# A change to a kernel

A Trainium2 kernel in raw Bass. Each change is traced through the code before it is run; then its result is given, and at the end why.

## The inputs

From the reference program:

~~~python
D_MODEL = 1024
BATCH = 1
SEQ = 256
DEPTH = 1
HEAD_DIM = 64
FOX_HEADS = 8
NSA_HEADS = 8
NSA_GROUPS = 2
NSA_HPG = NSA_HEADS // NSA_GROUPS
BRANCH_WIDTH = 512
N_BRANCH = 2
N_NSA_BRANCH = 3
ROPE_DIM = HEAD_DIM // 4
ROPE_THETA = 500000.0
Q_BLOCK = 128
CMP_LEN = 32
CMP_STRIDE = 16
CMP_HIDDEN = 2 * HEAD_DIM
SLC_LEN = 64
SLC_TOP = 16
WINDOW = 512
FORGET_BIAS_INIT = 4.0
FORCED_SCORE = 1e9
NEG_INF = -1e30
PEER_HEADS = 8
N_KEYS = 128
N_EXPERTS = N_KEYS * N_KEYS
PEER_QDIM = 256
PEER_TOPK = 16
PEER_CHUNK = 128
RMS_EPS = 1e-6
KV_WIDTH = NSA_GROUPS * HEAD_DIM
IN_SPLITS = (BRANCH_WIDTH, BRANCH_WIDTH, BRANCH_WIDTH, FOX_HEADS, BRANCH_WIDTH,
             KV_WIDTH, KV_WIDTH, KV_WIDTH, KV_WIDTH, KV_WIDTH, KV_WIDTH,
             NSA_HEADS * N_NSA_BRANCH, N_BRANCH * D_MODEL)
D_IN = sum(IN_SPLITS)
DELTA_HEAD_DIM = 128
DELTA_WIDTH = D_MODEL // 2
N_DELTA_HEADS = DELTA_WIDTH // DELTA_HEAD_DIM
SHORT_CONV = 5
CHUNK = 64
POOL_WINDOWS = (2, 4, 8, 16)
def setup_inputs(seed=0):
    out = dict(first_inputs(seed))
    for name, value in second_inputs(seed + 1).items():
        if name != "x":
            out[name + "_2"] = value
    return out
def setup_inputs(seed=0):
    import zlib
    import numpy as np
    out = dict(_drawn_inputs(seed))
    spreads = {}
    factors = {'norm_mix': 4.918,
     'fox_f_bias': 16.986,
     'nsa_cmp_pos': 7.747,
     'norm_ffn': 17.191,
     'norm_mix_w_2': 3.113,
     'head_norm_w_2': 5.809,
     'pool_scale_2': 4.03,
     'norm_ffn_w_2': 4.252,
     'norm_final_w_2': 8.081}
    for name, (base, spread) in spreads.items():
        noise = np.random.default_rng([zlib.crc32(name.encode()), seed]).standard_normal(out[name].shape)
        drawn = base * np.exp(spread * noise) if base else spread * noise
        out[name] = __import__('jax').numpy.asarray(drawn.astype(out[name].dtype))
    for name, factor in factors.items():
        out[name] = (out[name] * factor).astype(out[name].dtype)
    return out
~~~

## The kernel

This version passes the check below. Parts that the changes do not touch are left out, as marked.

~~~python
import concourse.bass as bass
from concourse import mybir
from contextlib import ExitStack
F32 = mybir.dt.float32
F32R = mybir.dt.float32r
U32 = mybir.dt.uint32
ALU = mybir.AluOpType
ACT = mybir.ActivationFunctionType
AX = mybir.AxisListType
P = 128
D = 1024
KB = D // P
S = 256
NT = S // P
# ... lines 15 to 20 left out
TOPK = 16
# ... lines 22 to 28 left out
    def __init__(self, eng, sem, n=0):
        self.eng, self.sem, self.n = eng, sem, n
# ... lines 31 to 58 left out
def build_kernel(nc, A, out):
    ctx = ExitStack()
    with ctx:
        def sb(stack, name, shape, dt=F32):
            return stack.enter_context(nc.sbuf_tensor(name, shape, dt))
        stage_sems = []
        def lasting_sem(name):
            return ctx.enter_context(nc.semaphore(name))
        def sem(name):
            stage_sems.append(nc.alloc_semaphore(name))
            return stage_sems[-1]
# ... lines 70 to 74 left out
        ident = sb(ctx, "ident", [P, P])
        h = sb(ctx, "h", [P, NT, D])
        gains = sb(ctx, "gains", [P, 4, KB])
        ss = sb(ctx, "ss", [P, 4])
        ps = ctx.enter_context(nc.psum_tensor("ps", [P, 8, BANK], F32))
        arena = sb(ctx, "arena", [P, NKEYS * S])
        hT = sb(ctx, "hT", [P, KB, S])
# ... lines 82 to 97 left out
        T.nc, T.A, T.ctx, T.sb, T.sem, T.link, T.ps = nc, A, ctx, sb, sem, link, ps
        T.chain_act, T.chain_dve = chain_act, chain_dve
        T.ident, T.h, T.gains, T.ss = ident, h, gains, ss
        T.out, T.arena = out, arena
        T.ring1_tile = ring1_tile
        T.ring1, T.ring2_sems, T.ring3_sems = ring1, ring2_sems, ring3_sems
        def stream1(g):
            return A["stream1"][g]
        T.stream1 = stream1
        def stream2(g):
            return A["stream2"][g]
        T.stream2 = stream2
        x_loaded = sem("x_loaded")
        with nc.Block() as block:
            @block.sync
            def _(sync):
                sync.dma_start(h[:, :, :], A["x"].rearrange("(t p) d -> p t d", p=P)).then_inc(x_loaded, 16)
                for g in range(RING1):
                    ring1.issue(sync, g, stream1(g))
            @block.scalar
            def _(act):
# ... lines 119 to 124 stand in the diff
        second = Carve(arena[:, RING2 * PW:])
        T.utok, T.pool_m, T.qkv = second(2, NT, 256), second(NT, 4, S), second(12, S)
        T.z = arena[:, 14 * PW:14 * PW + DHEADS * S].rearrange("p (h s) -> p h s", h=DHEADS)
        T.split_stack = ExitStack()
        split_tiles(T, T.split_stack, "first")
        mixer1(T)
        merge_and_peer(T)
        first.close()
        next_block()
        second_block(T)
def split_tiles(T, stack, name):
    r = lambda n, shape: stack.enter_context(T.nc.sbuf_tensor(f"{name}_{n}", [P, *shape], F32R))
    T.parts = r("h_parts", (2, KB, S))
    T.w_parts = r("w_parts", (2, 2, HW))
def front(T, name, gain, ring, g0, groups, small, refill, xs=None, late_gates=None):
# ... lines 140 to 146 stand in the diff
    per = 2 if ring is T.ring1 else 1
    n_split = sum(g[1] for g in groups if g[0] == "F")
    stack = ExitStack()
    if xs is None:
        xs = T.sb(stack, f"{name}_xs", [P, NT, D])
    def pieces_of(eng, body):
        done = 0
        for mode, pieces, dst, func in groups:
            loops = (pieces - 1) // 4 if per == 2 and pieces >= 8 else 0
            if loops:
                with eng.Fori(0, loops) as i:
# ... lines 158 to 160 left out
                body((mode, dst, func), p, done + p, 0)
            done += pieces
    def raw(u):
        if per == 2:
            return ring.piece(g0 + u).rearrange("p (k c) -> p k c", k=KB)
        return ring.piece(g0 + u // 2).rearrange("p (k c) -> p k c", k=KB)[:, :, (u % 2) * P:(u % 2 + 1) * P]
    parts_of = lambda u: [T.w_parts[:, u % 2, a, :].rearrange("p (k c) -> p k c", k=KB) for a in range(2)]
    with nc.Block() as block:
        @block.sync
        def _(sync):
# ... lines 171 to 178 stand in the diff
                ring.arrived(act, g0 + (u if per == 2 else u // 2), i)
                if u >= 2:
                    act.wait_ge(unit_done, i * 8 + (u - 1))
                nc.scalar.activation(parts_of(u)[0], raw(u), ACT.Copy).then_inc(w_high, 1)
            if n_split:
                split_high(0, 0)
# ... lines 185 to 196 stand in the diff
                if n + 1 < n_split:
                    split_high(2 * n + 2, i)
                    split_high(2 * n + 3, i)
                if mode == "F":
                    act.wait_ge(unit_done, i * 8 + 2 * (n + 1))
                else:
                    act.wait_ge(ring.used, g0 + per * (n + 1))
                nc.scalar.activation(dst[:, i * 4 + p, :], ps[:, n % 4, :], func).then_inc(bank_free, 1)
            pieces_of(act, body)
            if late_gates:
                late_gates[0](act, 0)
                late_gates[0](act, 1)
        @block.gpsimd
        def _(pool):
            if late_gates:
                late_gates[1](pool, 0)
                late_gates[1](pool, 1)
# ... lines 214 to 219 stand in the diff
            link(nc.vector.reciprocal(ss[:, 2:4], ss[:, 2:4]))
            for t in range(NT):
                nc.vector.tensor_scalar(xs[:, t, :], h[:, t, :], ss[:, 2 + t:3 + t], None, ALU.mult).then_inc(scaled, 1)
            def split_low(u, i):
# ... lines 224 to 233 stand in the diff
                                            ALU.subtract).then_inc(h_low, 1)
            def body(group, p, n, i):
                if n + 1 < n_split:
                    split_low(2 * n + 2, i)
                    split_low(2 * n + 3, i)
            pieces_of(dve, body)
        @block.tensor
        def _(pe):
            pe.wait_ge(scaled, NT)
            for b in range(TB):
                for kk in range(2):
                    for t in range(NT):
                        k = 2 * b + kk
# ... lines 247 to 258 stand in the diff
                        u = 2 * n + half
# ... lines 260 to 265 stand in the diff
                                if k == 0 and m == 0 and (per == 2 or half == 1):
                                    last.then_inc(ring.used, 1)
                        last.then_inc(unit_done, 1)
                        continue
                    if per == 2:
                        ring.arrived(pe, g, i)
                        w = raw(2 * n + half)
                        for t in range(NT):
                            at = t * S + half * P
                            for k in range(KB):
                                last = nc.tensor.matmul(ps[:, bank, at:at + P], hT[:, k, t * P:(t + 1) * P], w[:, k, :],
                                                        start=(k == 0), stop=(k == KB - 1))
                        last.then_inc(ring.used, 1)
                    else:
# ... lines 280 to 282 left out
                        for k in range(KB):
                            last = nc.tensor.matmul(ps[:, bank, half * S:(half + 1) * S], hT[:, k, half * P:(half + 1) * P],
# ... lines 285 to 298 left out
def mixer1(T):
    nc, A, ps, sem = T.nc, T.A, T.ps, T.sem
    stack = ExitStack()
    sb = lambda name, shape: T.sb(stack, name, shape)
    h, hT, ident, ring = T.h, T.hT, T.ident, T.ring1
# ... lines 304 to 326 left out
    def small(pe, done):
        pe.wait_ge(mix_consts, 16 * len(loads))
        for k in range(KB):
            nc.tensor.matmul(ps[:, 4, 0:S], small_w[:, k, 0:P], hT[:, k, :], start=(k == 0), stop=(k == KB - 1))
        for t in range(NT):
            for k in range(KB):
                last = nc.tensor.matmul(ps[:, 5, t * 24:(t + 1) * 24], hT[:, k, t * P:(t + 1) * P],
# ... lines 334 to 349 left out
    front(T, "mix", 0, ring, 0, [("F", 9, pieces(proj, 0, 9), ACT.Copy),
                                 ("T", 3, vdst, ACT.Copy)], small, refill, xs=T.arena[:, 20 * D:22 * D].rearrange("p (t d) -> p t d", t=NT), late_gates=(gate_split_high, gate_split_low))
# ... lines 352 to 385 left out
    with nc.Block() as block:
# ... lines 387 to 395 left out
        def _(pe):
# ... lines 397 to 431 left out
            for j in range(2):
                pe.wait_ge(hsum_ready, j + 1)
                for grp in range(2):
                    for par in range(2):
                        at = 64 * grp + 32 * par
                        last = nc.tensor.matmul(ps[:, 4 + j, 16 * grp:16 * grp + NCMP], hsum[:, j, :],
                                                ident[:, at:at + NCMP], start=(par == 0), stop=(par == 1))
# ... lines 439 to 454 left out
        def _(act):
# ... lines 456 to 460 left out
            link(nc.scalar.activation(ft[:, 2, :], ft[:, 2, :], ACT.Exp, scale=-1.0))
# ... lines 462 to 477 left out
        def _(dve):
            link = T.link(dve, "dve", T.chain_dve)
            nc.vector.memset(kb[:, :, :, NCMP:], 0.0).then_inc(kb_ready, 1)
            for j in range(2):
                tok = proj[:, KC + j, :].rearrange("p (a b) -> p a b", b=16)
                for lh in range(2):
                    nc.vector.tensor_tensor(
# ... lines 485 to 487 left out
                        ALU.add).then_inc(kb_ready, 1)
            nc.vector.tensor_scalar(ft[:, 0, :], ps[:, 4, 0:S], fbias[:, 0:1], None, ALU.add).then_inc(fz_ready, 1)
# ... lines 490 to 495 left out
            for j in range(4):
# ... lines 497 to 503 left out
                link(nc.vector.tensor_tensor(proj[:, b:b + 2, :], proj[:, b:b + 2, :], tmp, ALU.add))
            dve.wait_ge(fe_ready, 1)
            link(nc.vector.tensor_tensor(ft[:, 3, :], ft[:, 1, :], ft[:, 2, :], ALU.subtract))
            link(nc.vector.tensor_tensor_scan(clog[:, 0, :], ones_row[:, :], ft[:, 3, :], 0.0, ALU.mult, ALU.add))
# ... lines 508 to 517 left out
            link(nc.vector.tensor_tensor(kcmp[:, :, :], kcmp[:, :, :], kc_raw[:, :, :], ALU.add))
# ... lines 519 to 521 left out
def attention(T, stack, proj, vtok, gates, clog, kcmp, vcmp, causal, mask_cmp, sel8,
              gate_split_high, gate_split_low, gate_unit, gate_keep, gate_keep_late):
    nc, A, ps, sem = T.nc, T.A, T.ps, T.sem
    ring = T.ring1
    yT = T.carve(2, 4, S)
    LB = 3
# ... lines 528 to 544 left out
    with nc.Block() as block:
# ... lines 546 to 554 left out
        def _(pe):
# ... lines 556 to 579 left out
            def transposes(n):
# ... lines 581 to 585 left out
                for q in range(4):
                    for b in range(blocks):
# ... lines 588 to 590 left out
                        last = nc.tensor.transpose(at, lg[:, n % LB, q, cols], T.ident[:, :])
# ... lines 592 to 614 left out
        def _(dve):
            link = T.link(dve, "dve", T.chain_dve)
            def mask_max(n):
# ... lines 618 to 627 left out
                nc.vector.tensor_tensor(quad(x), sc(n)[:, :, :, 0:w],
                                        m.unsqueeze(1).unsqueeze(1).broadcast_to([P, 2, 2, w]), ALU.add).then_inc(masked, 1)
# ... lines 630 to 652 left out
        def _(act):
            def exps(n):
# ... lines 655 to 657 left out
                for q in range(4):
                    x = lg[:, n % LB, q, 0:w]
                    nc.scalar.activation(x, x, ACT.Exp, bias=stat[:, n % LB, 1, q:q + 1], scale=SCALE,
                                         accum_out=stat[:, n % LB, 2, q:q + 1]).then_inc(exp_done, 1)
# ... lines 662 to 689 left out
    T.yT, T.proj = yT, proj
def merge_and_peer(T):
    nc, A, ps, sem, ring = T.nc, T.A, T.ps, T.sem, T.ring1
    h, hT, ident = T.h, T.hT, T.ident
# ... lines 694 to 720 left out
    xs = sc[:, 1, :, :].rearrange("p (t k) c -> p t (k c)", t=NT)
# ... lines 722 to 726 left out
    gain = T.sb(stack, "ffn_gain", [P, D])
# ... lines 728 to 735 left out
    slot_of += [block16(13), block16(11), hT[:, :, :].rearrange("p k s -> p (k s)")]
# ... lines 737 to 746 left out
    uses, turn, before = {}, [], []
# ... lines 748 to 761 left out
    squares_done, mean_done, root_done, scaled, bank_ready, h_act, h_dve, h_high, h_low = (sem(f"ffn_{n}") for n in (
        "squares", "mean", "root", "scaled", "bank_ready", "h_act", "h_dve", "h_high", "h_low"))
# ... lines 764 to 770 left out
    row_ready, gain2_loaded, second_loaded, fin_h, fin_g, fin_sq, fin_part, fin_mean, fin_root, fin_inv = (sem(f"mid_{n}") for n in (
        "row", "gain", "second_loaded", "h", "g", "sq", "part", "mean", "root", "inv"))
# ... lines 773 to 781 left out
    with nc.Block() as block:
        @block.sync
        def _(sync):
            for i in range(2):
                sync.dma_start(subk[:, HEADS * i:HEADS * (i + 1), :], A["subkeys"][:, i]).then_inc(subk_loaded, 16)
            sync.dma_start(gain[:, :], A["norm_ffn"]).then_inc(peer_consts, 16)
# ... lines 788 to 797 left out
            sync.dma_start(gain[:, :], A["norm_final"]).then_inc(gain2_loaded, 16)
# ... lines 799 to 812 left out
        def _(pool):
            for u in range(UNITS):
                pool.wait_ge(idx_ready, u + 1)
                for k in range(TOPK):
# ... lines 817 to 821 left out
                    elif place_of(n) > AFTER_OUT:
                        pool.wait_ge(q0_ps, 4)
                        pool.wait_ge(h_low, 2)
# ... lines 825 to 832 left out
        def _(pe):
# ... lines 834 to 857 left out
            def transposes(t):
                for b in range(2):
                    pe.wait_ge(scaled, 2 * t + b + 1)
                    for k in range(4):
                        last = nc.tensor.transpose(ps[:, 2 * t + b, k * P:(k + 1) * P], xs[:, t, (4 * b + k) * P:(4 * b + k + 1) * P],
                                                   ident[:, :])
                    last.then_inc(bank_ready, 1)
            def first_queries(hd):
                for b in range(2):
                    pe.wait_ge((h_act, h_dve)[b], 4)
                    for c in range(2):
                        for k in range(4 * b, 4 * b + 4):
                            last = nc.tensor.matmul(ps[:, 2 + 4 * hd + c, 0:P], first_wq[hd][:, c, k, :], hT[:, k, tok(0)],
# ... lines 871 to 878 left out
            def second_queries(hd):
                for c in range(2):
                    for k in range(KB):
                        last = nc.tensor.matmul(ps[:, 6 + hd, c * P:(c + 1) * P], first_wq[hd][:, c, k, :], hT[:, k, tok(1)],
# ... lines 883 to 923 left out
            def second_transposes(t):
                for b in range(2):
                    pe.wait_ge(fin_scaled, 2 * t + b + 1)
                    for k in range(4):
                        last = nc.tensor.transpose(ps[:, 4 * t + b, k * P:(k + 1) * P], xs2[t][:, (4 * b + k) * P:(4 * b + k + 1) * P],
                                                   ident[:, :])
# ... lines 930 to 955 left out
            for j in range(QUADS):
# ... lines 957 to 959 left out
                if j == 1:
                    pe.wait_ge(h_low, 2)
# ... lines 962 to 996 left out
        def _(act):
# ... lines 998 to 1000 left out
            nc.scalar.activation(ssq[:, 12:13], ident[:, 0:1], ACT.Sqrt)
            def squares(t, b):
                act.wait_ge(res_done, 2 * t + b + 1)
                cols = slice(b * BANK, (b + 1) * BANK)
                nc.scalar.activation(xs[:, t, cols], h[:, t, cols], ACT.Square,
                                     accum_out=ssq[:, 2 * t + b:2 * t + b + 1]).then_inc(squares_done, 1)
            def root(t):
                act.wait_ge(mean_done, t + 1)
                nc.scalar.activation(ssq[:, 8 + t:9 + t], ssq[:, 6 + t:7 + t], ACT.Sqrt).then_inc(root_done, 1)
            def evacuate(t):
                act.wait_ge(bank_ready, 2 * t + 1)
                for k in range(4):
                    nc.scalar.activation(hT[:, k, tok(t)], ps[:, 2 * t, k * P:(k + 1) * P], ACT.Copy,
                                         scale=T.gains[:, 1, k:k + 1]).then_inc(h_act, 1)
# ... lines 1015 to 1028 left out
            def parts_high(t):
                act.wait_ge(h_act, 4 * (t + 1))
                act.wait_ge(h_dve, 4 * (t + 1))
                nc.scalar.activation(T.parts[:, 0, :, tok(t)], hT[:, :, tok(t)], ACT.Copy).then_inc(h_high, 1)
# ... lines 1033 to 1044 left out
            def weights(u):
                act.wait_ge(max_ready, u + 1)
                nc.scalar.activation(expw[:, u % 3, :], top[:, u % 2, :], ACT.Exp, bias=low_max[:, u % 3, 0:1],
                                     accum_out=expsum[:, u % 3, 0:1]).then_inc(exp_done, 1)
            def second_root(t):
                act.wait_ge(fin_mean, t + 1)
                nc.scalar.activation(fss[:, t, 6:8], fss[:, t, 4:6], ACT.Sqrt).then_inc(fin_root, 1)
            def second_evacuate(t):
                act.wait_ge(fin_bank, 2 * t + 1)
                for k in range(4):
                    nc.scalar.activation(hT[:, k, tok(t)], ps[:, 4 * t, k * P:(k + 1) * P], ACT.Copy,
                                         scale=T.gains[:, 2, k:k + 1]).then_inc(fin_act, 1)
            def second_high(t):
                for b in range(2):
                    act.wait_ge((fin_act, fin_dve)[b], 4 * (t + 1))
                    four = slice(4 * b, 4 * b + 4)
                    nc.scalar.activation(T.parts[:, 0, four, tok(t)], hT[:, four, tok(t)], ACT.Copy).then_inc(fin_high, 1)
# ... lines 1062 to 1066 left out
            def coefficients(i):
# ... lines 1068 to 1072 left out
                for n in range(n0, n0 + size):
                    if n >= DIAGS:
                        act.wait_ge(slot_free, n - DIAGS + 1)
                    nc.scalar.activation(diag[:, n % DIAGS, :], ident[:, :], ACT.Copy,
                                         scale=coef[:, u % 2, n % TOPK:n % TOPK + 1]).then_inc(diag_ready, 1)
# ... lines 1078 to 1096 left out
            for j in range(1, QUADS):
# ... lines 1098 to 1136 left out
                if j == QUADS // NT + 2:
                    act.wait_ge(fin_h, 1)
                    nc.scalar.activation(xs2[0], h[:, 0, :], ACT.Square, accum_out=fss[:, 0, 0:1]).then_inc(fin_sq, 1)
                if j == QUADS // NT + 3:
                    act.wait_ge(fin_g, 1)
                    act.wait_ge(fin_sq, 1)
                    nc.scalar.activation(xs2[0], gained[0], ACT.Square, accum_out=fss[:, 0, 1:2]).then_inc(fin_sq, 1)
# ... lines 1144 to 1152 left out
            for b in range(2):
                cols = slice(b * BANK, (b + 1) * BANK)
                act.wait_ge(fin_h, 2 + b)
                nc.scalar.activation(xs2[1][:, cols], h[:, 1, cols], ACT.Square, accum_out=fss[:, 1, b:b + 1]).then_inc(fin_sq, 1)
                if b == 0:
                    act.wait_ge(fin_g, 2)
                    act.wait_ge(fin_sq, 3)
                    nc.scalar.activation(xs2[1][:, cols], gained[1][:, cols], ACT.Square, accum_out=fss[:, 1, 2:3]).then_inc(fin_sq, 1)
# ... lines 1161 to 1163 left out
            nc.scalar.activation(h[:, 1, :], gained[1], ACT.Copy, scale=fss[:, 1, 8:9]).then_inc(fin_row, 1)
# ... lines 1165 to 1172 left out
        def _(dve):
            link = T.link(dve, "dve", T.chain_dve)
            for c in range(4):
# ... lines 1176 to 1182 left out
                nc.vector.tensor_tensor(merged[:, 2 * c:2 * c + 2, :].rearrange("p b s -> p (b s)"),
                                        mt[:, c % 2, 0, :], mt[:, c % 2, 1, :], ALU.add).then_inc(merge_ready, 1)
            def residual(t, b):
# ... lines 1186 to 1190 left out
                nc.vector.tensor_tensor(x, x, ps[:, 4 + 2 * t + b, :], ALU.add).then_inc(res_done, 1)
            def mean(t):
                dve.wait_ge(squares_done, 2 * t + 1)
                link(nc.vector.tensor_scalar(ssq[:, 4 + t:5 + t], ssq[:, 2 * t:2 * t + 1], 1.0 / D, EPS, ALU.mult, ALU.add))
                dve.wait_ge(squares_done, 2 * t + 2)
                nc.vector.scalar_tensor_tensor(ssq[:, 6 + t:7 + t], ssq[:, 2 * t + 1:2 * t + 2], 1.0 / D, ssq[:, 4 + t:5 + t],
                                               ALU.mult, ALU.add).then_inc(mean_done, 1)
            def scale(t):
                dve.wait_ge(root_done, t + 1)
                link(nc.vector.reciprocal(ssq[:, 10 + t:11 + t], ssq[:, 8 + t:9 + t]))
                for b in range(2):
                    cols = slice(b * BANK, (b + 1) * BANK)
                    nc.vector.tensor_scalar(xs[:, t, cols], h[:, t, cols], ssq[:, 10 + t:11 + t], None, ALU.mult).then_inc(scaled, 1)
            def evacuate(t):
                dve.wait_ge(bank_ready, 2 * t + 2)
                for k in range(4):
                    nc.vector.tensor_scalar(hT[:, 4 + k, tok(t)], ps[:, 2 * t + 1, k * P:(k + 1) * P], T.gains[:, 1, 4 + k:5 + k], None,
                                            ALU.mult).then_inc(h_dve, 1)
            def parts_low(t):
                dve.wait_ge(h_high, t + 1)
                nc.vector.tensor_tensor(T.parts[:, 1, :, tok(t)], hT[:, :, tok(t)], T.parts[:, 0, :, tok(t)].bitcast(F32),
                                        ALU.subtract).then_inc(h_low, 1)
            def split_low(u):
                dve.wait_ge(w_high, u - 3)
                high, low = parts_of(u)
                nc.vector.tensor_tensor(low, raw(u), high.bitcast(F32), ALU.subtract).then_inc(w_low, 1)
            def token_row(t):
                nc.vector.scalar_tensor_tensor(xrow(t), h[:, t, :], ssq[:, 10 + t:11 + t], gain[:, :], ALU.mult,
# ... lines 1219 to 1237 left out
            def pairs(u):
# ... lines 1239 to 1241 left out
                link(nc.vector.tensor_tensor(cand[:, :, :], v16[:, 0, :].unsqueeze(2).broadcast_to([P, TOPK, TOPK]),
                                             v16[:, 1, :].unsqueeze(1).broadcast_to([P, TOPK, TOPK]), ALU.add))
# ... lines 1244 to 1254 left out
            def experts_of(u):
# ... lines 1256 to 1260 left out
                nc.vector.scalar_tensor_tensor(idx[:, u % 3, :], i12[:, 0, :], float(NKEYS), i12[:, 1, :],
                                               ALU.mult, ALU.add).then_inc(idx_ready, 1)
            def dots(i):
                j, n0, size = groups[i]
                for n in range(n0, n0 + size):
                    u, k = n // TOPK, n % TOPK
                    dve.wait_ge(landed[place_of(n)], 16 * turn[n])
                    nc.vector.tensor_tensor_reduce(slot(n)[:, 0:D], slot(n)[:, 0:D], xrow(j // (QUADS // NT)), 1.0, 0.0,
                                                   ALU.mult, ALU.add, act_in[:, u % 2, k:k + 1]).then_inc(dot_done, 1)
# ... lines 1270 to 1285 left out
            def second_evacuate(t):
                dve.wait_ge(fin_bank, 2 * t + 2)
                for k in range(4):
                    nc.vector.tensor_scalar(hT[:, 4 + k, tok(t)], ps[:, 4 * t + 1, k * P:(k + 1) * P], T.gains[:, 2, 4 + k:5 + k], None,
                                            ALU.mult).then_inc(fin_dve, 1)
            def second_low(t):
                for b in range(2):
                    dve.wait_ge(fin_high, 2 * t + b + 1)
                    four = slice(4 * b, 4 * b + 4)
                    nc.vector.tensor_tensor(T.parts[:, 1, four, tok(t)], hT[:, four, tok(t)], T.parts[:, 0, four, tok(t)].bitcast(F32),
# ... lines 1296 to 1304 left out
            scale(0)
# ... lines 1306 to 1323 left out
            scale(1)
            split_low(4)
            split_low(5)
# ... lines 1327 to 1333 left out
            for j in range(1, QUADS):
                for n, i in enumerate(of_quad(j)):
# ... lines 1336 to 1343 left out
                    if n == 0 and j == QUADS // NT + 1:
                        dve.wait_ge(slot_free, FIRST)
                        nc.vector.tensor_tensor(h[:, 0, :], h[:, 0, :], ps[:, 4:6, :].rearrange("p b d -> p (b d)"), ALU.add).then_inc(fin_h, 1)
                    if n == 0 and j == QUADS // NT + 2:
                        dve.wait_ge(gain2_loaded, 16)
                        dve.wait_ge(fin_h, 1)
                        nc.vector.tensor_tensor(gained[0], h[:, 0, :], gain[:, :], ALU.mult).then_inc(fin_g, 1)
                    if n == 0 and j == QUADS // NT + 4:
                        dve.wait_ge(fin_sq, 2)
                        nc.vector.tensor_scalar(fss[:, 0, 2:3], fss[:, 0, 1:2], 1.0 / D, None, ALU.mult).then_inc(fin_part, 1)
                        link(nc.vector.tensor_scalar(fss[:, 0, 4:5], fss[:, 0, 0:1], 1.0 / D, EPS, ALU.mult, ALU.add))
                        dve.wait_ge(fin_part, 1)
                        nc.vector.scalar_tensor_tensor(fss[:, 0, 5:6], fss[:, 0, 4:5], EPS, fss[:, 0, 2:3], ALU.mult, ALU.add).then_inc(fin_mean, 1)
# ... lines 1357 to 1366 left out
                    if (j, n) in low_at:
                        split_low(low_at[j, n])
                    weigh(i)
            for b in range(2):
# ... lines 1371 to 1375 left out
                nc.vector.tensor_tensor(h[:, 1, cols], h[:, 1, cols], ps[:, 6 + b, :], ALU.add).then_inc(fin_h, 1)
                dve.wait_ge(fin_h, 2 + b)
                nc.vector.tensor_tensor(gained[1][:, cols], h[:, 1, cols], gain[:, cols], ALU.mult).then_inc(fin_g, 1)
# ... lines 1379 to 1381 left out
            link(nc.vector.tensor_tensor_reduce(xs2[1][:, 0:BANK], gained[1][:, right], gained[1][:, right], 1.0, 0.0,
                                                ALU.mult, ALU.add, fss[:, 1, 3:4]))
            link(nc.vector.tensor_scalar(fss[:, 1, 2:3], fss[:, 1, 2:3], 1.0 / D, None, ALU.mult))
            link(nc.vector.tensor_scalar(fss[:, 1, 0:1], fss[:, 1, 0:1], 1.0 / D, EPS, ALU.mult, ALU.add))
            dve.wait_ge(fin_sq, 5)
            link(nc.vector.scalar_tensor_tensor(fss[:, 1, 4:5], fss[:, 1, 1:2], 1.0 / D, fss[:, 1, 0:1], ALU.mult, ALU.add))
            link(nc.vector.scalar_tensor_tensor(fss[:, 1, 2:3], fss[:, 1, 4:5], EPS, fss[:, 1, 2:3], ALU.mult, ALU.add))
            nc.vector.scalar_tensor_tensor(fss[:, 1, 5:6], fss[:, 1, 3:4], 1.0 / D, fss[:, 1, 2:3], ALU.mult, ALU.add).then_inc(fin_mean, 1)
# ... lines 1390 to 1435 left out
def second_block(T):
    nc, A, ps, sem = T.nc, T.A, T.ps, T.sem
    h, hT, ident = T.h, T.hT, T.ident
    ring = T.ring2
    high = T.arena[:, RING2 * PW:]
    T.expert_ring = ExpertRing(T.arena, *T.ring3_sems)
# ... lines 1442 to 1467 left out
    T.low = T.sb(stack, "low", [P, 4 * PW])
# ... lines 1469 to 1481 left out
    pool_ps, pool_sb, pool2_ps, g_in, g_exp, al_exp, a_in = (sem(f"pl_{n}") for n in ("ps", "sb", "ps2", "g_in", "g_exp", "al_exp", "a_in"))
    with nc.Block() as block:
# ... lines 1484 to 1488 left out
        def _(act):
            link = T.link(act, "act", T.chain_act)
            for b in range(12):
                nc.scalar.activation(part(b // 4)[:, b % 4, :], qkv[:, b, :], ACT.Copy, scale=conv_w[:, b, 2:3]).then_inc(centre, 1)
# ... lines 1493 to 1502 left out
            for i in range(2):
                act.wait_ge(ss_sb, i + 1)
                nc.scalar.activation(rs[:, 8 * i:8 * i + 8], rs[:, 8 * i:8 * i + 8], ACT.Sqrt, scale=(float(DK), 1.0)[i]).then_inc(root, 1)
# ... lines 1506 to 1510 left out
            link(nc.scalar.activation(abr[:, 1, :, :, :], abr[:, 1, :, :, :], ACT.Exp, scale=-1.0))
# ... lines 1512 to 1522 left out
            for i in range(4):
                nc.scalar.activation(oT[:, 4 + i, :], ps[:, 2 + i // 2, (i % 2) * S:(i % 2 + 1) * S], ACT.Copy, scale=pool_scale[:, i:i + 1])
        @block.vector
        def _(dve):
            link = T.link(dve, "dve", T.chain_dve)
            def convolve(i, blocks, done):
                for tap in (0, 1, 3, 4):
                    off = tap - 2
                    lo, hi = max(0, -off), min(S, S - off)
                    for b in blocks:
                        y = part(i)[:, b % 4, lo:hi]
                        last = nc.vector.scalar_tensor_tensor(y, qkv[:, b, lo + off:hi + off], conv_w[:, b, tap:tap + 1], y,
                                                              ALU.mult, ALU.add)
# ... lines 1536 to 1545 left out
            nc.vector.tensor_tensor(abr[:, 0, :, :, :], abr[:, 0, :, :, :], dtb, ALU.add).then_inc(g_in, 1)
# ... lines 1547 to 1554 left out
            for i in range(2):
                dve.wait_ge(ss_ps, i + 1)
                nc.vector.tensor_scalar(rs[:, eight(i)], ps[:, (7, 0)[i], eight(i)], EPS, None, ALU.add).then_inc(ss_sb, 1)
            for i in range(2):
                dve.wait_ge(root, i + 1)
                link(nc.vector.reciprocal(rs[:, eight(i)], rs[:, eight(i)]))
                nc.vector.tensor_tensor(diag[:, eight(i), :], ident[:, :].unsqueeze(1).broadcast_to([P, 8, P]),
# ... lines 1562 to 1569 left out
            link(nc.vector.scalar_tensor_tensor(abr[:, 2, :, :, :], abr[:, 0, :, :, :], 0.0, abr[:, 1, :, :, :], ALU.max, ALU.add))
# ... lines 1571 to 1577 left out
        def _(pe):
            for t in range(NT):
                for k in range(KB):
                    last = nc.tensor.matmul(ps[:, 4, t * 16:(t + 1) * 16], hT[:, k, t * P:(t + 1) * P], ab_w[:, k, :],
                                            start=(k == 0), stop=(k == KB - 1))
            last.then_inc(ab_ps, 1)
            def token_input(n, t):
                w = ring.piece(8 + n).rearrange("p (k c) -> p k c", k=KB)
                for k in range(KB):
                    last = nc.tensor.matmul(ps[:, 2 + n, t * S:(t + 1) * S], hT[:, k, t * P:(t + 1) * P], w[:, k, :],
# ... lines 1588 to 1621 left out
            for b in range(2):
                for hd in range(DHEADS):
                    last = nc.tensor.transpose(ps[:, 4 + b, hd * P:(hd + 1) * P], qkT[:, 1, hd, b * P:(b + 1) * P], ident[:, :])
# ... lines 1625 to 1630 left out
            for b in range(2):
                for hd in range(DHEADS):
                    last = nc.tensor.transpose(ps[:, 6 + b, hd * P:(hd + 1) * P], vT[:, hd, b * P:(b + 1) * P], ident[:, :])
                last.then_inc(kv_ps, 1)
    delta(T, stack, z, oT, masks, inc, inc_own, decay_mask, eye_own, same_chunk, ones, head_norm, tok2, qkT, beta, g_)
def delta(T, stack, z, oT, masks, inc, inc_own, decay_mask, eye_own, same_chunk, ones, head_norm, tok2, qkT, beta, g_):
    nc, A, ps, sem = T.nc, T.A, T.ps, T.sem
    h, ident, ring = T.h, T.ident, T.ring2
# ... lines 1639 to 1660 left out
    with nc.Block() as block:
        @block.vector
        def _(dve):
# ... lines 1664 to 1675 left out
            for d in range(2):
# ... lines 1677 to 1680 left out
                nc.vector.scalar_tensor_tensor(rows, rows, 0.0, decay_mask[:, d, :].unsqueeze(1).broadcast_to([P, NT * DHEADS, CH]),
                                               ALU.min, ALU.add).then_inc(d2_in, 1)
# ... lines 1683 to 1752 left out
    with nc.Block() as block:
# ... lines 1754 to 1802 left out
        def _(act):
            for n in range(4, STEPS):
# ... lines 1805 to 1808 left out
                for u in range(2 * (n - 4), min(2 * (n - 4) + 2, 2 * NU)):
                    dst, by = ((kdec, scal[:, 2, :]), (kb_, scal[:, 3, :]))[u // NU]
                    v = u % NU
                    nc.scalar.activation(dst[:, v, :], tok2[:, 0, v // 8, v % 4, :], ACT.Copy, scale=by[:, v:v + 1])
# ... lines 1813 to 1846 left out
    with nc.Block() as block:
        @block.tensor
        def _(pe):
# ... lines 1850 to 1914 left out
            for n, t in enumerate((1, 0)):
                pe.wait_ge(on_r, n + 1)
                for hd in range(DHEADS):
                    last = nc.tensor.transpose(ps[:, t, hd * P:(hd + 1) * P], od[:, 0, t, hd, :], ident[:, :])
                last.then_inc(on_ps, 1)
        @block.vector
        def _(dve):
# ... lines 1922 to 1926 left out
            def add_sides(st, d):
# ... lines 1928 to 1930 left out
                nc.vector.tensor_tensor(od[cols, 0, t, :, :], od[cols, 1 - d, t, :, :], bank4(4 + d)[cols], ALU.add).then_inc(o_sum, 1)
            for st in range(4):
# ... lines 1933 to 1944 left out
                for n, d, c, u0, cols, t, half in both:
# ... lines 1946 to 1950 left out
                    else:
                        dve.wait_ge(s_sb, n - 1)
                        for q in range(4):
                            last = nc.vector.scalar_tensor_tensor(state[st + 1][:, d, q, :], state[st][:, d, q, :],
                                                                  egl[:, t, d, half, q:q + 1], bank4(6 + d)[:, q, :], ALU.mult, ALU.add)
# ... lines 1956 to 1964 left out
            nc.vector.tensor_scalar(orn[:, :, :], orn[:, :, :], 1.0 / DK, EPS, ALU.mult, ALU.add).then_inc(on_ms, 1)
# ... lines 1966 to 1975 left out
        def _(act):
# ... lines 1977 to 1980 left out
            nc.scalar.activation(warm[:, :], ones[:, 0:1], ACT.Sqrt)
# ... lines 1982 to 1986 left out
            for hd in range(DHEADS):
                last = nc.scalar.activation(od[:, 1, 1, hd, :], od[:, 0, 1, hd, :], ACT.Square, accum_out=orn[:, 1, hd:hd + 1])
            last.then_inc(on_sq, 1)
            act.wait_ge(on_ms, 1)
            nc.scalar.activation(orn[:, :, :], orn[:, :, :], ACT.Sqrt).then_inc(on_rt, 1)
    stack.close()
    experts(T, oT)
def experts(T, oT):
    nc, A, ps, sem = T.nc, T.A, T.ps, T.sem
    h, hT, ident, ring, ring2 = T.h, T.hT, T.ident, T.expert_ring, T.ring2
    expert_stack = ExitStack()
    low2 = T.sb(expert_stack, "low2", [P, 3 * PW])
    low_c, over_xs, over_hT = Carve(low2), Carve(low2), Carve(hT[:, :, :].rearrange("p k s -> p (k s)"))
    xs = low_c(NT, D)
# ... lines 2001 to 2022 left out
    ring.keep([spare[:, :], hT[:, :, :].rearrange("p k s -> p (k s)")], extra_loaded)
# ... lines 2024 to 2032 left out
    h_ready, o_squares, o_mean, o_root, o_gained, o_recip, o_gain, o_stored = (sem(f"fin_{n}") for n in (
        "h", "squares", "mean", "root", "gained", "recip", "gain", "stored"))
    o_normed, out_ps = [sem(f"fin_normed{t}") for t in range(NT)], sem("fin_out_ps")
    used = lambda n, e: e * PER + n
    ss = T.ss
# ... lines 2038 to 2040 left out
    with nc.Block() as block:
# ... lines 2042 to 2078 left out
        def _(pe):
# ... lines 2080 to 2087 left out
            def turn(c):
# ... lines 2089 to 2092 left out
                for kk in range(2):
                    for t in range(NT):
                        last = nc.tensor.transpose(ps[:, 4 + 2 * (c % 2) + kk, t * P:(t + 1) * P],
                                                   h[:, t, (2 * c + kk) * P:(2 * c + kk + 1) * P], ident[:, :])
                    last.then_inc(turned, 1)
            def route(c):
# ... lines 2099 to 2101 left out
                for t in range(NT):
                    for k in (2 * c, 2 * c + 1):
                        last = nc.tensor.matmul(ps[:, t, 0:NEXP], hT[:, k, t * P:(t + 1) * P], router_w[:, k, :],
# ... lines 2105 to 2121 left out
            for t in range(NT):
                last = nc.tensor.transpose(ps[0:NEXP, 5, t * P:(t + 1) * P], probs[:, t, :], ident[:, :])
# ... lines 2124 to 2192 left out
        def _(act):
            nc.scalar.activation(og[:, 0:1], T.ss[:, 0:1], ACT.Sqrt)
            def square(c):
                act.wait_ge(res2, c + 1)
                for t in range(NT):
                    nc.scalar.activation(squares, h[:, t, 256 * c:256 * (c + 1)], ACT.Square,
                                         accum_out=part_ss[:, t, c:c + 1]).then_inc(sq_sum, 1)
                    act.wait_ge(sq_sum, 2 * c + t + 1)
            def keep_left(c):
                act.wait_ge(turned, 2 * c + 1)
                nc.scalar.activation(hT[:, 2 * c, :], ps[:, 4 + 2 * (c % 2), 0:S], ACT.Copy, scale=T.gains[:, 3, 2 * c:2 * c + 1]).then_inc(hT_act, 1)
# ... lines 2204 to 2212 left out
            nc.scalar.activation(rms[:, 1, :], rms[:, 0, :], ACT.Sqrt).then_inc(root_in, 1)
            act.wait_ge(ex_sub, 1)
            nc.scalar.activation(probs[:, :, :], probs[:, :, :], ACT.Exp).then_inc(ex_exp, 1)
            for t in range(NT):
                nc.scalar.activation(xs[:, t, :], h[:, t, :], ACT.Copy, scale=rms[:, 1, t:t + 1]).then_inc(xs_all, 1)
                act.wait_ge(xs_all, t + 1)
                nc.scalar.activation(xs_parts[:, 0, t, :], xs[:, t, :], ACT.Copy).then_inc(xs_high, 1)
            for k in range(KB):
                act.wait_ge(xg_ps, k + 1)
                nc.scalar.activation(xg[:, k, :], ps[:, k % 4, :], ACT.Copy, scale=T.gains[:, 3, k:k + 1]).then_inc(xg_sb, 1)
# ... lines 2223 to 2232 left out
            for half in range(2):
                for t in range(NT):
                    cols_h = slice(half * BANK, (half + 1) * BANK)
                    act.wait_ge(h_ready, 2 * half + t + 1)
                    nc.scalar.activation(junk, h[:, t, cols_h], ACT.Square,
                                         accum_out=ssq[:, 2 * half + t:2 * half + t + 1]).then_inc(o_squares, 1)
                    act.wait_ge(o_squares, 2 * half + t + 1)
            act.wait_ge(o_mean, 1)
            nc.scalar.activation(ss[:, 2:4], ss[:, 2:4], ACT.Sqrt).then_inc(o_root, 1)
            act.wait_ge(o_gained, 2)
            act.wait_ge(o_recip, 1)
            nc.scalar.activation(h[:, 1, :], gained, ACT.Copy, scale=ss[:, 3:4]).then_inc(o_normed[1], 1)
        @block.vector
        def _(dve):
# ... lines 2247 to 2251 left out
            for c in range(4):
                dve.wait_ge(ring2.used, G2_OUT + c + 1)
                x = h[:, :, 256 * c:256 * (c + 1)]
                nc.vector.tensor_tensor(x, x, ps[:, c, :].rearrange("p (t c) -> p t c", t=NT), ALU.add).then_inc(res2, 1)
# ... lines 2256 to 2263 left out
            nc.vector.tensor_scalar(rms[:, 0, :], rms[:, 0, :], 1.0 / D, EPS, ALU.mult, ALU.add).then_inc(mean_in, 1)
# ... lines 2265 to 2285 left out
            nc.vector.tensor_tensor(diag[:, :, :], place_f[:, :].unsqueeze(1).broadcast_to([NEXP, NEXP, CAP]),
                                    ident[0:NEXP, 0:NEXP].unsqueeze(2).broadcast_to([NEXP, NEXP, CAP]), ALU.mult).then_inc(rep_ready, 1)
# ... lines 2288 to 2308 left out
            for half in range(2):
                for t in range(NT):
                    cols_h = slice(half * BANK, (half + 1) * BANK)
                    dve.wait_ge(out_ps, 2 * half + t + 1)
                    nc.vector.tensor_tensor(h[:, t, cols_h], h[:, t, cols_h], ps[:, 2 * t + half, :], ALU.add).then_inc(h_ready, 1)
            dve.wait_ge(o_squares, 4)
            link(nc.vector.tensor_tensor(ss[:, 0:2], ssq[:, 0:2], ssq[:, 2:4], ALU.add))
            nc.vector.tensor_scalar(ss[:, 2:4], ss[:, 0:2], 1.0 / D, EPS, ALU.mult, ALU.add).then_inc(o_mean, 1)
            dve.wait_ge(o_root, 1)
            nc.vector.reciprocal(ss[:, 2:4], ss[:, 2:4]).then_inc(o_recip, 1)
            dve.wait_ge(o_recip, 1)
            dve.wait_ge(o_gain, 16)
            nc.vector.scalar_tensor_tensor(h[:, 0, :], h[:, 0, :], ss[:, 2:3], gain_f, ALU.mult, ALU.mult).then_inc(o_normed[0], 1)
        @block.gpsimd
        def _(pool):
            for t in range(NT):
                pool.wait_ge(xs_high, t + 1)
                nc.gpsimd.tensor_tensor(xs_parts[:, 1, t, :], xs[:, t, :], xs_parts[:, 0, t, :].bitcast(F32), ALU.subtract).then_inc(xs_low, 1)
# ... lines 2327 to 2465 left out
~~~

## The check

Each version is built for the chip and then run in the instruction-level simulator with its race detector on. The run must end, and the outputs must be finite and agree with the reference within bounds. A version can fail by a data race, a semaphore race, a deadlock, NaN or inf, wrong values, a read of memory that it has not written, or a refusal by the build. The simulator fills memory that was never written with NaN and refuses most reads of bytes that still belong to an earlier tile. The race detector takes semaphore waits and drains, with what follows from them, as order. Queue order serves between TensorE's matmuls and transposes, except in the row-tile case below; on another engine it does not order a compute instruction's write after an earlier compute instruction's read, whatever the distance. It also counts as data races, when nothing orders them, two engines on one PSUM bank and 32-partition quadrant, reads included; two matmuls from different row tiles of one tiling mode into one bank and quadrant; and two Pool instructions in which different Q7 cores both read or both write the same 16 partitions, the cores being counted from each operand's start partition. A wait on an engine's compute instruction covers its earlier compute instructions. Most reads of SBUF or PSUM bytes last written under another tensor's name are refused, padding included.

## Change 1, to the kernel above

~~~diff
--- before.py
+++ after.py
@@ -119,6 +119,7 @@
                 act.dma_start(gains[:, :, :], A["gains"]).then_inc(consts_loaded, 16)
                 act.dma_start(ident[:, :], A["ident"]).then_inc(consts_loaded, 16)
                 act.wait_ge(consts_loaded, 32)
+                nc.scalar.activation(ss[:, 3:4], ident[:, 0:1], ACT.Sqrt)
                 act.wait_ge(x_loaded, 16)
         T.hT, T.conv_w, T.ab_w = hT, conv_w, ab_w
         T.ring2 = Ring([arena[:, i * PW:(i + 1) * PW] for i in range(RING2)], *ring2_sems)
@@ -140,7 +141,7 @@
     nc, ps, hT, h, ss = T.nc, T.ps, T.hT, T.h, T.ss
     sem = T.sem
     squares_done, mean_done, root_done, scaled = (sem(f"{name}_{s}") for s in ("squares", "mean", "root", "scaled"))
-    bank_ready, bank_free = sem(f"{name}_bank_ready"), sem(f"{name}_bank_free")
+    bank_ready, bank_free, right_out = sem(f"{name}_bank_ready"), sem(f"{name}_bank_free"), sem(f"{name}_right_out")
     small_done = sem(f"{name}_small_done")
     h_high, h_low, w_high, w_low, unit_done = (sem(f"{name}_{s}") for s in ("h_high", "h_low", "w_high", "w_low", "unit_done"))
     TB = 4
@@ -171,8 +172,7 @@
             refill(sync)
         @block.scalar
         def _(act):
-            for t in range(NT):
-                nc.scalar.activation(xs[:, t, :], h[:, t, :], ACT.Square, accum_out=ss[:, t:t + 1]).then_inc(squares_done, 1)
+            nc.scalar.activation(xs[:, 0, :], h[:, 0, :], ACT.Square, accum_out=ss[:, 0:1]).then_inc(squares_done, 1)
             act.wait_ge(mean_done, 1)
             nc.scalar.activation(ss[:, 2:4], ss[:, 2:4], ACT.Sqrt).then_inc(root_done, 1)
             def split_high(u, i):
@@ -185,12 +185,10 @@
                 split_high(1, 0)
             for b in range(TB):
                 act.wait_ge(bank_ready, b + 1)
-                for kk in range(2):
-                    k = 2 * b + kk
-                    nc.scalar.activation(hT[:, k, :], ps[:, b, kk * S:(kk + 1) * S], ACT.Copy,
-                                         scale=T.gains[:, gain, k:k + 1]).then_inc(bank_free, 1)
+                nc.scalar.activation(hT[:, 2 * b, :], ps[:, b, 0:S], ACT.Copy, scale=T.gains[:, gain, 2 * b:2 * b + 1]).then_inc(bank_free, 1)
                 if n_split:
-                    act.wait_ge(bank_free, 2 * (b + 1))
+                    act.wait_ge(bank_free, b + 1)
+                    act.wait_ge(right_out, b + 1)
                     nc.scalar.activation(T.parts[:, 0, 2 * b:2 * b + 2, :], hT[:, 2 * b:2 * b + 2, :], ACT.Copy).then_inc(h_high, 1)
             def body(group, p, n, i):
                 mode, dst, func = group
@@ -214,6 +212,8 @@
         @block.vector
         def _(dve):
             link = T.link(dve, "dve", T.chain_dve)
+            nc.vector.tensor_tensor_reduce(xs[:, 1, :], h[:, 1, :], h[:, 1, :], 1.0, 0.0, ALU.mult, ALU.add,
+                                           ss[:, 1:2]).then_inc(squares_done, 1)
             dve.wait_ge(squares_done, NT)
             nc.vector.tensor_scalar(ss[:, 2:4], ss[:, 0:2], 1.0 / D, EPS, ALU.mult, ALU.add).then_inc(mean_done, 1)
             dve.wait_ge(root_done, 1)
@@ -224,10 +224,17 @@
                 dve.wait_ge(w_high, i * 8 + (u + 1))
                 high, low = parts_of(u)
                 nc.vector.tensor_tensor(low, raw(u), high.bitcast(F32), ALU.subtract).then_inc(w_low, 1)
+            def evacuate_right(b):
+                dve.wait_ge(bank_ready, b + 1)
+                nc.vector.tensor_scalar(hT[:, 2 * b + 1, :], ps[:, b, S:2 * S], T.gains[:, gain, 2 * b + 1:2 * b + 2], None,
+                                        ALU.mult).then_inc(right_out, 1)
+            evacuate_right(0)
             if n_split:
-                split_low(0, 0)
-                split_low(1, 0)
                 for b in range(TB):
+                    if b < 2:
+                        split_low(b, 0)
+                    if b + 1 < TB:
+                        evacuate_right(b + 1)
                     dve.wait_ge(h_high, b + 1)
                     two = slice(2 * b, 2 * b + 2)
                     nc.vector.tensor_tensor(T.parts[:, 1, two, :], hT[:, two, :], T.parts[:, 0, two, :].bitcast(F32),
@@ -247,12 +254,9 @@
                         last = nc.tensor.transpose(ps[:, b, kk * S + t * P:kk * S + (t + 1) * P],
                                                    xs[:, t, k * P:(k + 1) * P], T.ident[:, :])
                 last.then_inc(bank_ready, 1)
-            pe.wait_ge(bank_free, KB)
-            if n_split:
-                pe.wait_ge(h_low, TB)
             def body(group, p, n, i):
                 mode, bank = group[0], n % 4
-                pe.wait_ge(bank_free, i * 4 + (KB + n - 3))
+                pe.wait_ge(bank_free, i * 4 + (TB + n - 3))
                 for half in range(2):
                     g = g0 + (2 * n + half if per == 2 else n)
                     if mode == "F":
@@ -260,6 +264,8 @@
                         pe.wait_ge(w_low, i * 8 + (u + 1))
                         wh, wl = parts_of(u)
                         for k in range(KB):
+                            if u == 0 and k % 2 == 0:
+                                pe.wait_ge(h_low, k // 2 + 1)
                             for m, (w, x) in enumerate(((wh, 0), (wl, 0), (wh, 1))):
                                 last = nc.tensor.matmul(ps[:, bank, half * S:(half + 1) * S], w[:, k, :], T.parts[:, x, k, :],
                                                         start=(k == 0 and m == 0), stop=(k == KB - 1 and m == 2))
~~~

### Trace

1. The hunks in order.
- Hunk 1: ACT adds `Sqrt` from `ident[:, 0:1]` into `ss[:, 3:4]` in the opening block.
- Hunk 2: new semaphore `right_out`.
- Hunk 3: ACT squares only tile 0 (`xs[:, 0, :]`, `ss[:, 0:1]`, one `squares_done`).
- Hunk 4: ACT evacuates only `ps[:, b, 0:S]` into `hT[:, 2b, :]`. `bank_free` rises by 1 per bank instead of 2. The high split waits on `bank_free >= b+1` and `right_out >= b+1`.
- Hunk 5: DVE squares tile 1 with `tensor_tensor_reduce` (`xs[:, 1, :]`, `ss[:, 1:2]`, one `squares_done`).
- Hunk 6: DVE `evacuate_right(b)` reads `ps[:, b, S:2*S]` into `hT[:, 2b+1, :]` and increments `right_out`. `split_low(0/1)` moves into the loop.
- Hunk 7: PE loses `wait_ge(bank_free, KB)` and `wait_ge(h_low, TB)`. The body threshold becomes `TB + n - 3`.
- Hunk 8: PE waits on `h_low >= k//2+1` inside unit 0.

2. Geometry of `ps`. The shape is `[P, 8, BANK]` F32. The Trainium skill, "PSUM — Partial Sum Buffer", gives 8 banks of 2 KiB per partition, 512 fp32 each. The line `ps[:, bank, half * S:(half + 1) * S]` with half 0 and 1 and S = 256 fills 512 columns. So `ps[:, b, :]` is one bank, with `0:S` at bytes 0 to 1023 and `S:2*S` at bytes 1024 to 2047 of that bank. Both slices span all 128 partitions, which is all four quadrants.

3. Who signals the banks. PE runs `pe.wait_ge(scaled, NT)`, then for b = 0..3 issues four transposes into `ps[:, b, kk*S + t*P : ...]` (columns 0, 128, 256, 384), then `last.then_inc(bank_ready, 1)`. `bank_ready` takes the values 1, 2, 3, 4, one per finished bank.

4. The two readers of bank 0.
- ACT: `act.wait_ge(bank_ready, 1)`, then `activation(hT[:, 0, :], ps[:, 0, 0:256], Copy)`, incrementing `bank_free` to 1.
- DVE: `evacuate_right(0)` runs `dve.wait_ge(bank_ready, 1)`, then `tensor_scalar(hT[:, 1, :], ps[:, 0, 256:512], ...)`, incrementing `right_out` to 1.

Does anything order these two reads? The DVE waits ahead of its read are `squares_done >= 2`, `root_done >= 1`, the `link` on the reciprocal, and `bank_ready >= 1`. `squares_done` and `root_done` come from ACT instructions issued before the ACT evacuation. `bank_ready` comes from PE, whose only earlier printed wait is `scaled`, a DVE signal. None of these follows from `bank_free`.

On ACT, the waits ahead of its read are `mean_done`, the ring waits in `split_high(0,0)` and `split_high(1,0)`, and `bank_ready >= 1`. The wait `act.wait_ge(right_out, b + 1)` stands after the ACT read and guards only the `T.parts` copy. DVE never waits on `bank_free`.

The same page of the skill states that a ScalarE read and a VectorE read of one bank and quadrant collide even at disjoint columns, and the check counts such a pair as a data race, reads included. Bank 0 therefore has two unordered readers on two engines.

5. The later trips.
- b = 1: DVE issues `split_low(0,0)` (waits `w_high >= 1`, from ACT's `split_high`, which precedes every evacuation), then `evacuate_right(1)` on `bank_ready >= 2`. ACT reads bank 1 after waiting `right_out >= 1`, which covers only DVE's bank 0 read. This pair is unordered as well.
- b = 2: `evacuate_right(2)` follows `wait_ge(h_high, 1)`, which covers ACT's read of bank 0 only. ACT's read of bank 2 follows `right_out >= 2`, covering bank 1 only.
- b = 3: `evacuate_right(3)` follows `h_high >= 2`, which covers ACT through bank 1. ACT's read follows `right_out >= 3`.

The conflict repeats on all four banks.

6. Is this code reached? `mixer1` calls `front(T, "mix", 0, ring, 0, [("F", 9, ...), ("T", 3, ...)], ...)`, so `n_split = 9` and `per = 2`. It is the first stage after the opening block, and every trip above runs.

7. Hunk 1: a race before that point? The read of `ident` follows `wait_ge(consts_loaded, 32)`, which is both DMAs at 16 each. The write to `ss[:, 3:4]` carries no increment. The next writer of those bytes is DVE's `tensor_scalar(ss[:, 2:4], ...)`, behind `squares_done >= 2`. That value needs the increment from ACT's later Square, and a wait on an engine's compute instruction covers its earlier compute instructions. The write-after-write is ordered by that wait. The values are sqrt(0) and sqrt(1), both finite.

8. Hunks 3 and 5. `squares_done` receives one increment from ACT and one from DVE. The wait is for NT = 2, which only both together can meet, so no semaphore race arises.
- That wait also orders DVE's own write of `ss[:, 1:2]` and `xs[:, 1, :]` before the later DVE read of `ss[:, 0:2]` and the rewrite of `xs`.
- All operands are SBUF F32 starting at partition 0, in the argument form used in `dots`.
- DVE now reads `h[:, 1, :]` with no wait of its own on `x_loaded`. The only printed wait is `act.wait_ge(x_loaded, 16)` in the earlier block. What a block boundary orders across engines is not printed. The `gains` read in `evacuate_right` is covered through `root_done` from ACT.

9. Deadlock? ACT trip b needs `right_out >= b+1`. DVE gives `right_out` = 1 on `bank_ready >= 1`. It gives `right_out` = b+2 before waiting on `h_high >= b+1`, so DVE is always one bank ahead. `split_low(0)` and `split_low(1)` need `w_high` 1 and 2, which ACT produces before its loop. PE's transposes need only `scaled`. No cycle forms.

10. PE thresholds. After the opening, `bank_free` = 4, and body n adds one.
- n = 0 waits for 1, n = 1 for 2, n = 3 for 4: ACT has read bank n.
- n = 4 waits for 5: the copy-out of body 0 in bank 0.
- n = 11 waits for 12: body 7, bank 3.

The offsets match the former 8-based ones. DVE's reads of the banks are covered by `h_low`, whose trip b comes after `evacuate_right(b)` on DVE. The first matmul into bank 0 follows `h_low >= 1`. By k = 6 of unit 0, PE has waited for `h_low >= 4`, which covers all four right halves and all of `T.parts`. The "T" matmuls reading `hT` come later on PE and inherit those waits. Lines 158 to 160, which decide how n and i are passed inside `Fori`, are left out, and so is the place where `small`, which reads `hT`, is called.

11. Build legality. `evacuate_right` has one PSUM tensor input, an SBUF pointer scalar and an SBUF F32 output, all legal on DVE. One semaphore is added and no memory.

12. Weighing. The values are arithmetically the same as before, and no deadlock, ambiguous wait or illegal operand was found. The unwaited DVE read of `h` depends on unprinted block behaviour, and if it failed it would also be a data race. The certain fault is in steps 4 and 5: ACT reading `ps[:, b, 0:S]` and DVE reading `ps[:, b, S:2*S]`, both released by `bank_ready >= b+1`, with no semaphore between them on any schedule. The forecast is a PSUM bank conflict, reported as a data race, first at bank 0 in the "mix" front.

Verdict before the run: it fails with a data race (chance of passing: 3 in 100).

### Result

The version failed with a data race.

~~~text
PsumBankConflict: PSUM bank conflict (core 0): Activation READ(ps) and the earlier DVE READ(ps) both use PSUM bank 0, partitions 0-31, and nothing orders them: the earlier instruction is DVE instruction #7 and engine Activation is only synchronized with DVE instructions through #6.
Prior Instruction I-295 : DVE TensorScalarPtr wait:S[mix_bank_ready]>=1 out=[dt.float32@hT_set+256:[[2048, 128], [1, 256]]] in=[dt.float32@ps_set+256:[[4096, 128], [1, 256]], dt.float32@gains_set+1:[[32, 128], [1, 1]]] op0=AluOpType.mult reverse0=False op1=AluOpType.bypass reverse1=False apply_transpose=False is_tensor_scalar_addr=False is_scalar_tensor_tensor=False is_tensor_tensor_scan=False negate_second_output=False  update:S[mix_right_out]++1
Current Instruction I-152 : ACT Activation wait:S[mix_bank_ready]>=1 out=[dt.float32@hT_set:[[2048, 128], [1, 256]]] in=[dt.float32@ps_set:[[4096, 128], [1, 256]], 0, dt.float32@gains_set:[[32, 128], [1, 1]], 0] func=ActivationFunctionType.Copy  update:S[mix_bank_free]++1
~~~

## Trying a fix

Steps 4 and 5 found it: the ACT read of `ps[:, 0, 0:256]` waits only on `mix_bank_ready`, like DVE #7, the `ps_set+256` read in `evacuate_right(0)`, while ACT is synchronized with DVE through #6. A repair must order the two readers of every bank; `bank_free` can do so.

~~~diff
--- before.py
+++ after.py
@@ -226,5 +226,5 @@
                 nc.vector.tensor_tensor(low, raw(u), high.bitcast(F32), ALU.subtract).then_inc(w_low, 1)
             def evacuate_right(b):
-                dve.wait_ge(bank_ready, b + 1)
+                dve.wait_ge(bank_free, b + 1)
                 nc.vector.tensor_scalar(hT[:, 2 * b + 1, :], ps[:, b, S:2 * S], T.gains[:, gain, 2 * b + 1:2 * b + 2], None,
                                         ALU.mult).then_inc(right_out, 1)
~~~

ACT raises `bank_free` to b + 1 after its read of bank b, so DVE reads each bank second, and PE's writes follow transitively. The new wait makes no cycle: ACT's read of bank b + 1 needs only `right_out` at b + 1, which DVE gives before waiting on that bank. Later `bank_free` increments follow on ACT. The remaining risk lies in left-out lines, such as where `small`, which reads `hT`, is called. Chance of passing: 88 in 100.

The patched version passed the check.

The pass confirms that `bank_free` orders both reads of each bank, in the simulator and not on a chip. The patch cures the fault and keeps the split. It gives up the overlap: with the `right_out` wait, the ACT and DVE reads now alternate across all four banks. "needs only `right_out`" is false: ACT's read of bank b + 1 also waits for `bank_ready`. Ordering is not the only repair: with each bank read by one engine alone, no pair would be left to order. The other hunks passed together, so none is proven alone.

## Why change 1 failed

The rule comes from the check and from the Trainium skill, "PSUM — Partial Sum Buffer": two engines may not touch one bank and quadrant unordered, reads and disjoint columns included. Before the change ACT alone read both halves. A chip would be harmed when the reads overlap: that page reports `PSUM_COLLISION` and wrong read data for this pairing on trn2. This kernel on a chip: not run.

The trace in hindsight. Step 4 decided it. One clause of step 4 is false: `squares_done` does not come from ACT alone, since DVE's `tensor_tensor_reduce` gives one of its two increments, as step 8 says. The conclusion of step 4 is not affected. Step 5's conflicts on banks 1 to 3 follow from the code, but the message reports bank 0 alone. Its words "covering bank 1 only" are too narrow, since `right_out >= 2` covers DVE's read of bank 0 too; bank 2 stays uncovered either way. Step 8 rested on unprinted block behaviour for the DVE read of `h[:, 1, :]`. The patched version keeps that read, so the check accepts it. Step 10 rested on the left-out `Fori` lines and on `small`. Its thresholds stand unchanged in the patched version, and the check accepts them too. Step 9's lead of DVE over ACT holds in the failing version's code on trips 0 to 2. Its "always" is too wide: on trip 3 no bank is left, `right_out` ends at 4, and no wait needs more. In the patched version DVE's read of a bank waits for ACT's, and the run still ended.

To carry over. When a PSUM evacuation is split between ScalarE and VectorE, check the bank index of each read: reads of disjoint columns of one bank and quadrant can still collide unless a semaphore wait or a drain, directly or through other engines, orders them.
